# A change to a kernel

A Trainium2 kernel in Tile. Each change is traced through the code before it is run; then its result is given, and at the end why.

## The inputs

From the reference program:

~~~python
D_MODEL = 1024
BATCH = 1
SEQ = 256
DEPTH = 1
DEC_BATCH = 1
DEC_SEQ = 2048
PAST_LEN = 512
GRID_W = 64
N_HEADS = 4
HEAD_DIM = 64
V_DIM = 2 * HEAD_DIM
ATTN_WIDTH = N_HEADS * V_DIM
QK_WIDTH = N_HEADS * 2 * HEAD_DIM
N_FOUR_GROUPS = 4
FOUR_GROUP = 128
FOUR_WIDTH = N_FOUR_GROUPS * FOUR_GROUP
PROJ_WIDTH = 2 * QK_WIDTH + ATTN_WIDTH + FOUR_WIDTH
MIX_WIDTH = ATTN_WIDTH + FOUR_WIDTH
D_FF = 4 * D_MODEL
ROPE_BASE = 10000.0
ROPE_AXIS_DIM = HEAD_DIM // 2
Q_BLOCK = 128
EPS = 1e-6
kernel_name = "hybrid_diffattn_fnet_prefix_dit_step"
_drawn_inputs = setup_inputs
def setup_inputs(seed: int = 0) -> dict:
    key = jax.random.key(seed)
    ks = jax.random.split(key, 24)
    f32 = jnp.float32
    nrm = lambda k, shape, s: (jax.random.normal(k, shape, f32) * s)
    return {
        'x_prompt': nrm(ks[0], (BATCH, SEQ, D_MODEL), 1.0),
        'x_sample': nrm(ks[1], (DEC_BATCH, DEC_SEQ, D_MODEL), 1.0),
        'c': nrm(ks[2], (DEC_BATCH, D_MODEL), 1.0),
        'cache_k': nrm(ks[3], (DEC_BATCH, DEPTH, PAST_LEN, N_HEADS, 2, HEAD_DIM), 1.0),
        'cache_v': nrm(ks[4], (DEC_BATCH, DEPTH, PAST_LEN, N_HEADS, V_DIM), 1.0),
        'c_ctx': nrm(ks[5], (D_MODEL,), 1.0),
        'w_mod': nrm(ks[6], (DEPTH, D_MODEL, 6 * D_MODEL), 0.5 * D_MODEL ** -0.5),
        'b_mod': nrm(ks[7], (DEPTH, 6 * D_MODEL), 0.02),
        'norm1_g': 1.0 + nrm(ks[8], (DEPTH, D_MODEL), 0.02),
        'w_in': nrm(ks[9], (DEPTH, D_MODEL, PROJ_WIDTH), D_MODEL ** -0.5),
        'q_norm_g': 1.0 + nrm(ks[10], (DEPTH, HEAD_DIM), 0.02),
        'k_norm_g': 1.0 + nrm(ks[11], (DEPTH, HEAD_DIM), 0.02),
        'lambda_q1': nrm(ks[12], (DEPTH, HEAD_DIM), 0.1),
        'lambda_k1': nrm(ks[13], (DEPTH, HEAD_DIM), 0.1),
        'lambda_q2': nrm(ks[14], (DEPTH, HEAD_DIM), 0.1),
        'lambda_k2': nrm(ks[15], (DEPTH, HEAD_DIM), 0.1),
        'subln_g': 1.0 + nrm(ks[16], (DEPTH, V_DIM), 0.02),
        'w_four': nrm(ks[17], (DEPTH, N_FOUR_GROUPS, FOUR_GROUP, FOUR_GROUP), FOUR_GROUP ** -0.5),
        'w_out': nrm(ks[18], (DEPTH, MIX_WIDTH, D_MODEL), MIX_WIDTH ** -0.5),
        'norm2_g': 1.0 + nrm(ks[19], (DEPTH, D_MODEL), 0.02),
        'w1': nrm(ks[20], (DEPTH, D_MODEL, D_FF), D_MODEL ** -0.5),
        'w2': nrm(ks[21], (DEPTH, D_FF, D_MODEL), D_FF ** -0.5),
    }
def setup_inputs(seed=0):
    import zlib
    import numpy as np
    out = dict(_drawn_inputs(seed))
    spreads = {}
    factors = {'cache_k': 4.783,
     'cache_v': 4.024,
     'norm1_g': 3.117,
     'q_norm_g': 8.0,
     'k_norm_g': 2.759,
     'lambda_q1': 8.0,
     'lambda_k1': 3.667,
     'lambda_q2': 64.0,
     'lambda_k2': 8.0,
     'subln_g': 23.943,
     'norm2_g': 6.17}
    for name, (base, spread) in spreads.items():
        noise = np.random.default_rng([zlib.crc32(name.encode()), seed]).standard_normal(out[name].shape)
        drawn = base * np.exp(spread * noise) if base else spread * noise
        out[name] = __import__('jax').numpy.asarray(drawn.astype(out[name].dtype))
    for name, factor in factors.items():
        out[name] = (out[name] * factor).astype(out[name].dtype)
    return out
~~~

## The kernel

This version passes the check below. Parts that the changes do not touch are left out, as marked.

~~~python
import functools
import math
from contextlib import ExitStack
import numpy as np
import concourse.bass as bass
import concourse.tile as tile
from concourse import mybir
from concourse.masks import make_identity
F32 = mybir.dt.float32
F32R = mybir.dt.float32r
AF = mybir.ActivationFunctionType
ALU = mybir.AluOpType
# ... lines 13 to 27 left out
TSTEP, AVS = 5.2, 6
# ... lines 29 to 32 left out
def body(tc, a, out):
    nc = tc.nc
    ctx = ExitStack()
    with ctx:
# ... lines 37 to 162 left out
        def mod_T(pool, pps, xn, scale, shift0, s, nm, bufs=1):
            hT = pool.tile([P, KD, P], F32, tag="hT", name=f"hT{nm}", bufs=bufs)
            for b in range(2):
                pt = pps.tile([P, 4, P], F32, tag="pt", name=f"pt{nm}_{b}")
# ... lines 167 to 256 left out
                pt = pp.tile([P, 4, P], F32, tag="pt", name=f"pt{nm}")
# ... lines 258 to 357 left out
                    pt0 = [pp.tile([P, 4, P], F32, tag="pt", name=f"pta0_{b}") for b in range(2)]
# ... lines 359 to 415 left out
                    pt1 = [pp.tile([P, 4, P], F32, tag="pt", name=f"pta1_{b}") for b in range(2)]
# ... lines 417 to 558 left out
        with ExitStack() as c2:
# ... lines 560 to 618 left out
            def even_odd(n, t):
                d, T = DD[n], n // P // 2
                ps = pp.tile([P, 512], F32, tag="y", name=f"rev{n}_{t}", bufs=3)
                nc.tensor.matmul(ps, jm, d[2 * T - 1 - t], start=True, stop=False)
                nc.tensor.matmul(ps, kn if t == 0 else k0, d[(2 * T - t) % (2 * T)], start=False, stop=True)
# ... lines 624 to 626 left out
                if t == 0:
                    V.tensor_copy(o[0:1, :], d[T][0:1, :])
# ... lines 629 to 701 left out
                        prep(2)
                last_put = put(2048)
                for n, (ea, ma, eb, mb), w, p in (
                        ("p", (lambda: PR, "c256", lambda: PR, "s256"), 256, put_prompt),
                        ("e", (lambda: EO[512, "e"], "c1024", lambda: EO[512, "o"], "s1024"), 256, put(1024)),
                        ("f", (lambda: EO[256, "e"], "c512", lambda: EO[256, "o"], "s512"), 128, put(512)),
                        ("l", (lambda: S3, "c256", lambda: S3, "s256"), 256, put(256))):
                    for g in range(4):
                        nA = ab(g, 0, ea(), MT[ma], w, n)
                        nB = ab(g, 1, eb(), MT[mb], w, n)
                        last_put(*pend)
                        last_put, pend = p, (g, nA, nB)
                        if n == "p" and g == 0:
                            k_store(0, NK[0] // P - 1, parts[0])
                        if n == "e" and g == 0:
                            q_store(LAST, parts[1])
                        prep(1)
                last_put(*pend)
            c2.close()
            right.close()
        kv_even = ExitStack()
        WOUT, LASTO, MIX0 = [], [], []
        c3o = ExitStack()
        with ExitStack() as c3_:
            aks = [kv_even.enter_context(tc.tile_pool(name="a_ke", bufs=1, side="right", reuse_waits="tile")),
                   c3_.enter_context(tc.tile_pool(name="a_ko", bufs=1, side="right", reuse_waits="tile"))]
            at = c3_.enter_context(tc.tile_pool(name="a_t", bufs=2, reuse_waits="tile"))
            ap = c3_.enter_context(tc.tile_pool(name="a_p", bufs=5, reuse_waits="tile"))
            kp = c3_.enter_context(tc.tile_pool(name="a_kp", bufs=1, reuse_waits="tile"))
            pPO = c3o.enter_context(tc.tile_pool(name="a_po", bufs=1, space=PSUM, reuse_waits="tile"))
            pS = c3_.enter_context(tc.tile_pool(name="a_ps", bufs=1, space=PSUM, reuse_waits="tile"))
            PCUT = 1024
            @functools.cache
            def PRO():
                return pPO.tile([P, 512], F32, tag="po", name="po")
            class Head:
                def __init__(self, s, h):
                    self.s, self.h, self.nm = s, h, f"{'sp'[s]}{h}"
                    self.nk = NK[s]
                    self.nkt, self.nbk = self.nk // P, (self.nk + 511) // 512
                    self.ng = (NS, NP)[s] // 256
                    self.tok0 = (NP, 0)[s] // P
                    self.hc = slice(h * P, h * P + P)
                def load_k(self):
                    ak = self.ak = kp if self.s else aks[self.h % 2]
                    self.KS = []
                    for m in range(2):
                        t = ak.tile([P, self.nk], F32R, tag=f"KS{m}_{self.s}", name=f"KS{m}{self.nm}")
                        nc.sync.dma_start(f32(t), kd[self.s][self.h, m])
                        self.KS.append(t)
                def load_v(self):
                    s, h, ak = self.s, self.h, self.ak
                    self.V = ak.tile([P, self.nkt, 2, P], F32R, tag=f"V_{s}", name=f"V{self.nm}")
                    nc.sync.dma_start(f32(self.V), vd[s][h])
                    self.vf = {}
                    if not s:
                        for kb in FULL:
                            t = ak.tile([P, 2, P], F32, tag=f"vf{kb}", name=f"vf{kb}{self.nm}")
                            r = (kb - 4) * P
                            nc.sync.dma_start(t, vs[r:r + 2 * P, self.hc].rearrange("(t p) e -> p t e", p=P))
                            self.vf[kb] = t
            class Group:
                def __init__(self, hd, g):
                    self.hd, self.g, self.nm = hd, g, f"{hd.nm}_{g}"
                    self.S, self.mx, self.sm, self.p0, self.p1, self.tot = {}, {}, {}, {}, {}, {}
                    self.pt, self.A = {}, {}
                    self.po, self.half = None, []
                    self.nmul = 0
                    self.edge = 20 * g - 1 if hd.h == hd.s == 0 and g < 2 else None
                    self.last = hd.h == H - 1 and g == NS // 256 - 1
                    self.drain = hd.h == H - 1 and g == NS // 256 - 2
                def qload(self):
                    self.Q = at.tile([P, 2, 2, 256], F32R, tag="Q", name=f"Q{self.nm}", bufs=3)
                    nc.sync.dma_start(f32(self.Q), qd[self.hd.s][self.hd.h, self.g])
                    self.op = aks[0] if self.last else at
                    self.s0e = self.op.tile([P, 2], F32, tag="s0e", name=f"s0e{self.nm}", bufs=1 if self.last else 6)
                def bank(self, nm, tag):
                    if self.edge is not None:
                        self.edge += 1
                        n = self.edge % (7 if self.last or self.drain else 8)
# ... lines 782 to 788 stand in the diff
                    if m == 0 and b == 0:
                        nm = f"{self.nm}_{j}"
                        self.mx[j] = at.tile([P, 2, 8], F32, tag="mx", name=f"mx{nm}", bufs=4)
                        self.sm[j] = at.tile([P, 2, 8], F32, tag="smx", name=f"sm{nm}", bufs=4)
                        self.tot[j] = at.tile([P, 4], F32, tag="tot", name=f"tot{nm}", bufs=4)
                    w = min(512, self.hd.nk - b * 512)
                    S = self.bank(f"S{self.nm}_{j}_{m}_{b}", "S")
                    for x in range(2):
                        nc.tensor.matmul(S[:, :w], self.Q[:, x, m, j * P:j * P + P], self.hd.KS[m][:, b * 512:b * 512 + w],
                                         start=(x == 0), stop=(x == 1))
                    self.S[j, m, b] = S[:, :w]
                def rowmax(self, j, m, b):
                    nc.vector.tensor_reduce(self.mx[j][:, m, b:b + 1], self.S[j, m, b], axis=AX.X, op=ALU.max)
                def comb(self, j, m):
                    nc.vector.tensor_reduce(self.mx[j][:, m, 6:7], self.mx[j][:, m, 0:self.hd.nbk], axis=AX.X, op=ALU.max, negate=True)
                def exp(self, j, m, b):
                    nk, nm = self.hd.nk, f"{self.nm}_{j}"
                    c0 = b * 512
                    S = self.S.pop((j, m, b))
                    w = S.shape[1]
                    if m == 0:
                        if b == 0:
                            self.p0[j] = ap.tile([P, nk], F32, tag="P0", name=f"P0{nm}")
                        dst = self.p0[j][:, c0:c0 + w]
                    else:
                        x = int(c0 >= PCUT)
                        if (j, x) not in self.p1:
                            self.p1[j, x] = at.tile([P, min(nk, (PCUT, 2560 - PCUT)[x])], F32, tag=f"P1{x}_{self.hd.s}", name=f"P1{nm}_{x}")
                        dst = self.p1[j, x][:, c0 - x * PCUT:c0 - x * PCUT + w]
                    nc.scalar.activation(dst, S, AF.Exp, bias=self.mx[j][:, m, 6:7], accum_out=self.sm[j][:, m, b:b + 1])
                def combine(self, j):
                    nk, tot = self.hd.nk, self.tot[j]
                    nc.vector.tensor_reduce(tot[:, 0:2], self.sm[j][:, :, 0:self.hd.nbk], axis=AX.X, op=ALU.add)
                    nc.vector.reciprocal(tot[:, 2:3], tot[:, 1:2])
                    nc.gpsimd.tensor_scalar(tot[:, 3:4], tot[:, 0:1], tot[:, 2:3], nlam, op0=ALU.mult, op1=ALU.mult)
                    nc.gpsimd.tensor_scalar(self.s0e[:, j:j + 1], tot[:, 0:1], tot[:, 0:1], EPS, op0=ALU.mult, op1=ALU.mult)
                    for x in range(2):
                        lo, hi = (512 if j and self.last else 0, PCUT)[x], min(nk, (PCUT, 2560)[x])
                        if hi <= lo:
                            continue
                        p = self.p1[j, x][:, lo - x * PCUT:hi - x * PCUT]
                        d = self.p0[j][:, lo:hi]
                        nc.gpsimd.tensor_scalar(p, p, tot[:, 3:4], 0.0, op0=ALU.mult, op1=ALU.add)
                        nc.gpsimd.tensor_add(d, d, p)
                def combine_v(self, j):
                    d = self.p0[j][:, 0:512]
                    nc.vector.scalar_tensor_tensor(d, self.p1[j, 0][:, 0:512], self.tot[j][:, 3:4], d, op0=ALU.mult, op1=ALU.add)
                def tr(self, kb):
                    if not kb:
                        self.edge = -1 if self.last else None
                    if self.drain and kb == 10:
                        self.edge = -1
                    pt = self.bank(f"pt{self.nm}_{kb}", "pt")
                    for t in range(2):
                        for j in range(2):
                            c = (t * 2 + j) * P
                            nc.tensor.transpose(pt[:, c:c + P], self.p0[j][:, (kb + t) * P:(kb + t + 1) * P], ident)
                    self.pt[kb] = pt
                def ah(self, kb):
                    full = kb in self.hd.vf
                    t = at.tile([P, 512], F32 if full else F32R, tag="af" if full else "ah", name=f"ah{self.nm}_{kb}", bufs=2 if full else 4)
                    (nc.vector.tensor_copy if self.drain and kb == FULL[0] else nc.scalar.copy)(t, self.pt[kb])
                    self.A[kb] = [t]
                def al(self, kb):
                    t = at.tile([P, 512], F32R, tag="al", name=f"al{self.nm}_{kb}", bufs=4)
                    nc.vector.tensor_sub(t, self.pt[kb], f32(self.A[kb][0]))
                    self.A[kb].append(t)
                def mul(self, kb):
                    if self.po is None:
                        self.po = PRO()
                    A = self.A.pop(kb)
                    for t in range(2):
                        c = slice(t * 256, t * 256 + 256)
                        first = self.nmul == 0
                        self.nmul += 1
                        last = self.nmul == self.hd.nkt
                        if len(A) == 1:
                            x = P if kb in self.half and not t else 0
                            nc.tensor.matmul(self.po[:, x:256], self.hd.vf[kb][:, t, :], A[0][:, t * 256 + x:t * 256 + 256], start=first, stop=last)
                        else:
# ... lines 869 to 934 left out
            ev = []
            def add(t, fn, *args):
                ev.append((t, len(ev), fn, args))
            T = TSTEP
            u = T / 5.0
            def load_wout():
                ak = aks[0]
                wv = a["w_out"][0].rearrange("(k p) n -> p k n", p=P)
                ts = [ak.tile([P, NK[0]], F32R, tag=f"KS{m}_0", name=f"wout{m}") for m in range(2)]
                ts.append(ak.tile([P, NK[0] // P, 2, P], F32R, tag="V_0", name="wout2").rearrange("p t x e -> p (t x e)"))
                for n, k in ((0, 0), (0, 1), (1, 2), (1, 3), (2, 4), (2, 5), (2, 6), (2, 7)):
                    w = f32(ts[n])[:, k % 2 * D:k % 2 * D + D] if n < 2 else f32(ts[n])[:, (k - 4) * D:(k - 3) * D]
                    nc.sync.dma_start(w, wv[:, k, :])
                    WOUT.append(w)
                MIX0.extend((f32(ts[0])[:, 2 * D:2 * D + 512], f32(ts[2])[:, 4 * D:5 * D].rearrange("p (k t) -> p k t", t=P)))
                nc.sync.dma_start(MIX0[1][:, 4:8, :], four[:, 0:P].rearrange("(k p) t -> p k t", p=P))
            def mix0_load():
                nc.sync.dma_start(MIX0[0], att[0])
            def mix0_tr(gr):
                MIX0.append(gr.bank("pmx0", "pt"))
                for k in range(4):
                    nc.tensor.transpose(MIX0[2][:, k * P:k * P + P], MIX0[0][:, k * P:k * P + P], ident)
            def mix0_copy():
                nc.scalar.activation(MIX0[1][:, 0:4, :].rearrange("p k t -> p (k t)"), MIX0[2], AF.Copy, scale=cols[:, 96:97])
            for h in range(H):
                hd, hp = Head(0, h), Head(1, h)
                base = h * 32 * T
                add(base - 18 * T + 0.7 if h else -3.04 * T, hd.load_k)
                add(base - 14 * T + 0.7 if h else 0.9 * T, hd.load_v)
                add(base + 2 * T + 0.7, hp.load_k)
                add(base + 2 * T + 0.71, hp.load_v)
                gp = Prompt(hp, 0)
                G = [base + (AVS + 4 * g) * T for g in range(8)]
                add(G[1] - 3 * T, gp.qload)
                for j in range(2):
                    for m in range(2):
                        for t, fn in ((0.4, gp.scores), (0.85, gp.rowmax), (2.7, gp.exp)):
                            add(G[1 + 2 * j + m] + t * u, fn, j, m)
                    add(G[2 + 2 * j] + 8 * u, gp.combine, j)
                for t, fn, *args in ((0.25, gp.tr, 0), (0.9, gp.ah), (1.4, gp.al), (15.4, gp.mul, 0), (17.0, gp.mul, 1),
                                     (20.85, gp.o3), (39.5, gp.o4), (40.2, gp.o5), (40.6, gp.o6)):
                    add(G[5] + (t - 5 if h == H - 1 and t > 30 else t) * u, fn, *args)
                for g in range(hd.ng):
                    gr = Group(hd, g)
                    add(base - (4 if h or g > 1 else 3) * T + 0.6 * u if base else -3.03 * T, gr.qload)
                    for st in range(4):
                        j, m = divmod(st, 2)
                        t0 = base + st * T
                        for b in range(hd.nbk):
                            add(t0 - T + (0.76 + 0.66 * b) * u, gr.fill, j, m, b)
                            add(t0 - T + (1.26 + 0.66 * b) * u, gr.rowmax, j, m, b)
                            add(t0 + 0.66 * b * u, gr.exp, j, m, b)
                        add(t0 - 0.45 * u, gr.comb, j, m)
                        if m:
                            add(t0 + (4.5 if gr.last and j else 5.9) * u, gr.combine, j)
                            if gr.last and j:
                                add(t0 + T + 5.3 * u, gr.combine_v, j)
                    kbs = list(range(0, hd.nkt, 2))
                    for q in range(4):
                        w = base + (AVS + q) * T
                        if q % 2 == 0:
                            order = [kbs.pop(0) for _ in range(2)]
                            tr_t, ah_t, al_t = [0.9, 2.2], [3.3, 3.8], [4.6, 5.2]
                        else:
                            order = [kbs.pop(0) for _ in range(3)]
                            tr_t, ah_t, al_t = [0.9, 2.2, 3.86], [3.3, 3.8, 4.4], [None, 4.6, 5.2]
                        for n, kb in enumerate(order):
                            add(w + tr_t[n] * u, gr.tr, kb)
                            add(w + (2.0 if gr.drain and kb == FULL[0] else ah_t[n]) * u, gr.ah, kb)
                            if al_t[n]:
                                add(w + al_t[n] * u, gr.al, kb)
                            add(w + T + (3.9 + 0.01 * n) * u, gr.mul, kb)
                            if q == 3 and not n:
                                add(w + 3.95 * u, gr.mul_part, kb)
                    w = base + (AVS + 5) * T + 1.0 * u
                    for t, fn in ((0, gr.o1), (0.4, gr.o2), (0.75 if gr.last else 4.25, gr.o3), (8.5, gr.o4), (9.2, gr.o5), (9.6, gr.o6)):
                        if gr.last and t:
                            LASTO.append(fn)
                        else:
                            add(w + t * u, fn)
# ... lines 1015 to 1022 stand in the diff
        ORDER = (1, 6, 2, 7, 5, 4, 3)
        NF = DFF // P // 2
        w1s = a["w1"][0].rearrange("(k p) f -> p k f", p=P)
        RAW, HR = {}, {}
        def bf(q):
            b, f = divmod(q, NF)
            return b, (NF - 1 - f if b % 2 else f)
        def raw(nm, src):
            t = ms1.tile([P, 512], F32, tag="raw", name=nm, bufs=8)
            nc.sync.dma_start(t.rearrange("p (k f) -> p k f", f=src.shape[-1]) if len(src.shape) == 3 else t, src)
            return t
        def w_load(q):
            RAW[q] = {}
            for n in range(2):
                c0 = n * (DFF // 2) + bf(q)[1] * P
                for m in range(2):
                    nm = f"a{n + 1}{m + 1}"
                    RAW[q][nm] = raw(f"{nm}_{q}", w1s[:, 4 * m:4 * m + 4, c0:c0 + P])
        def hr_load(nm, src):
            t = ms1.tile([P, 4, 384], F32, tag="hr", name=nm, bufs=3)
            nc.sync.dma_start(t, src)
            return t
        def h_load(b, p):
            HR[b, p] = hr_load(f"hr{b}_{p}", hop[p][b])
        OPB, AHEAD = 9, 6
        PO = (1, 2, 6, 7, 5, 3, 4)
        w2s = a["w2"][0].rearrange("(n k p) o -> p n k o", p=P, k=16)
        TR, TO, SR, SO, own = {}, {}, {}, {}, {}
        def op(nm, shared=True):
            if shared:
                return [ms2.tile([P, 512], F32R, tag=f"op{x}", name=f"op{x}{nm}", bufs=OPB) for x in "hl"]
            return [own["wk"].tile([P, 512], F32R, tag=f"t{x}", name=f"t{x}{nm}", bufs=16 + AHEAD - OPB) for x in "hl"]
        def t_load(n):
            p, k = PO[n // 16], n % 16
            TR[n] = []
            for rc in {1: (11,), 2: (21,), 3: (22,), 5: (0,), 7: (1,), 6: (2,), 4: (2, 21)}[p]:
                r, c = divmod(rc, 10)
                src = w2s[:, r - 1, k, (c - 1) * 512:c * 512] if r else tsum[k][:, c]
                TR[n].append(raw(f"b{rc}_{n}", src))
        def t_prep(n):
            src, *more = TR.pop(n)
            for t in more:
                nc.vector.tensor_sub(src, src, t)
            hi, lo = op(f"T{n}", n % (16 + AHEAD) < OPB)
            nc.scalar.copy(hi, src)
            nc.vector.tensor_sub(lo, src, f32(hi))
            TO[n] = hi, lo
        def s_load(m):
            i, r = divmod(m, 12)
            b, c = divmod(r, 4)
            SR[m] = hr_load(f"sr{m}", sop[PO[i]][b][:, 4 * c:4 * c + 4, :])
        def s_prep(m):
            src = SR[m // 2][:, m % 2 * 2:m % 2 * 2 + 2, :]
            pool, bufs = (ms2s, 2) if m % 3 < 2 else (own["t6"], 1)
            hi, lo = (pool.tile([P, 2, 384], F32R, tag=f"s{x}", name=f"s{x}{m}", bufs=bufs) for x in "hl")
            nc.scalar.copy(hi, src)
            nc.vector.tensor_sub(lo, src, f32(hi))
            SO[m] = hi, lo
        LEAD = 4
        NQ = 3 * NF
        TSETS = [b * NF + q for b, q0, w in ((0, 4, 5), (1, 1, 6), (2, 1, 5)) for q in range(q0, q0 + 2 * w, 2)]
        ITEMS = []
        for q in range(NQ):
            ITEMS += [(q, 1), (q, 6)] + ([(q - 1, 3)] if q else []) + [(q, 2), (q, 7), (q, 5), (q, 4)]
        ITEMS.append((NQ - 1, 3))
        def wset(q):
            return q - 1 if q and q % NF == 0 else q
        WO5, HO, LO, hp = {}, {}, [], {}
        LEFT = {1: "a11", 2: "a12", 3: "s4", 4: "a22", 5: "s1", 6: "s2", 7: "s3"}
        def w_cast(n):
            if n < len(ITEMS):
                q, p = wset(ITEMS[n][0]), ITEMS[n][1]
                if (q, p) not in WO5:
                    WO5[q, p] = op(f"W{q}_{p}")
                    nc.scalar.copy(WO5[q, p][0], RAW[q][LEFT[p]])
                    LO.append((q, p))
        def w_low():
            for q, p in LO:
                hi, lo = WO5[q, p]
                nc.vector.tensor_sub(lo, RAW[q][LEFT[p]], f32(hi))
# ... lines 1103 to 1146 left out
        with c3o, ExitStack() as c4, ExitStack() as c4x, ExitStack() as c4w:
            tm = c4.enter_context(tc.tile_pool(name="o_m", bufs=2, reuse_waits="tile"))
            wl1 = c4.enter_context(tc.tile_pool(name="o_wl", bufs=1, reuse_waits="tile"))
            t4 = c4.enter_context(tc.tile_pool(name="o_t", bufs=2, reuse_waits="tile"))
# ... lines 1151 to 1219 left out
            def finish(i):
# ... lines 1221 to 1231 left out
                T = [t4.tile([P, 4, P], F32, tag="ht", name=f"ht{n}_{t}", bufs=6) for n in range(4)]
                nc.gpsimd.tensor_sub(T[0], b12, b11)
                nc.gpsimd.tensor_sub(T[1], b22, T[0])
                nc.gpsimd.tensor_sub(T[2], b22, b12)
                nc.gpsimd.tensor_sub(T[3], T[1], b21)
                for p, src in ((1, b11), (6, T[1]), (2, b21), (7, T[2]), (5, T[0]), (4, T[3]), (3, b22)):
# ... lines 1238 to 1314 left out
        with c5r, ExitStack() as c5:
# ... lines 1316 to 1393 left out
            FIN = {}
# ... lines 1395 to 1423 left out
            def fin_sums(n):
                b11, b21, b12, b22 = FIN["a"][:, 0], FIN["a"][:, 1], FIN["h"][:, 0:4, :], FIN["h"][:, 4:8, :]
                if n == 0:
                    T = FIN["T"] = flat("tf").rearrange("p (n k t) -> p n k t", n=3, t=P)
                    nc.vector.tensor_sub(T[:, 0], b12, b11)
                    nc.vector.tensor_sub(T[:, 1], b22, T[:, 0])
                else:
                    T = FIN["T"]
                    nc.vector.tensor_sub(b12, b22, b12)
                    nc.vector.tensor_sub(T[:, 2], T[:, 1], b21)
                    FIN["t"] = ((5, T[:, 0]), (6, T[:, 1]), (7, b12), (4, T[:, 2]), (3, b22))
# ... lines 1435 to 1673 left out
~~~

## The check

Each version is built for the chip and then run in the instruction-level simulator with its race detector on. The run must end, and the outputs must be finite and agree with the reference within bounds. A version can fail by a data race, a semaphore race, a deadlock, NaN or inf, wrong values, a read of memory that it has not written, or a refusal by the build. The simulator fills memory that was never written with NaN and refuses most reads of bytes that still belong to an earlier tile. Tile gives a tile its slot at its first write; tiles of one tag take their slots in the order in which the code first writes them, while other ready work may be reordered; a deadlock over slots is found when the kernel is built. The race detector takes semaphore waits and drains, with what follows from them, as order. Queue order serves between TensorE's matmuls and transposes, except in the row-tile case below; on another engine it does not order a compute instruction's write after an earlier compute instruction's read, whatever the distance. It also counts as data races, when nothing orders them, two engines on one PSUM bank and 32-partition quadrant, reads included; two matmuls from different row tiles of one tiling mode into one bank and quadrant; and two Pool instructions in which different Q7 cores both read or both write the same 16 partitions, the cores being counted from each operand's start partition. A wait on an engine's compute instruction covers its earlier compute instructions. Most reads of SBUF or PSUM bytes last written under another tensor's name are refused, padding included.

## Change 1, to the kernel above

~~~diff
--- before.py
+++ after.py
@@ -782,7 +782,7 @@
                         if n == 7:
                             return PRO()
                         tag = "pt" if n > 4 else "S"
-                    if self.g == 1 and self.edge == 29:
+                    if self.g == 1 and self.edge == 31:
                         self.edge = None
                     return pS.tile([P, 512], F32, tag=tag, name=nm, bufs=5 if tag == "S" else 2)
                 def fill(self, j, m, b):
@@ -1015,8 +1015,8 @@
                     base += 4 * T
             add(base - 16 * T, load_wout)
             add(base + T + 0.7 * u, mix0_load)
-            add(base + (AVS - 3) * T + 3.88 * u, mix0_tr, gr)
-            add(base + (AVS - 3) * T + 4.45 * u, mix0_copy)
+            add(base + (AVS - 1) * T + 3.88 * u, mix0_tr, gr)
+            add(base + (AVS - 1) * T + 4.45 * u, mix0_copy)
             with tc.manual_schedule():
                 for _, _, fn, args in sorted(ev, key=lambda e: (e[0], e[1])):
                     fn(*args)
~~~

### Trace

1. The diff, hunk by hunk.
 - Hunk 1: in `Group.bank`, `self.edge == 29` becomes `self.edge == 31`. It decides which group 1 score blocks use tag "S" (5 bufs), tag "pt" (2 bufs) or the single `PRO()` bank.
 - Hunk 2: `mix0_tr` and `mix0_copy` move from `(AVS - 3) * T` to `(AVS - 1) * T`. This moves one `bank` call of the last group and its copy into `MIX0[1]`.

2. Counts. `kbs` is consumed as 2+3+2+3 = 10 pairs, so nkt = 20, nk = 2560 and nbk = 5. Each group makes 20 fills. For h = 0, `20 * g - 1` gives group 0 edges 0..19 and group 1 edges 20..39. T = 5u.

3. When does the new test fire? At edge 31, n = 31 % 8 = 7, and `if n == 7: return PRO()` returns above the test. At the next call edge is 32. So `self.edge == 31` is never seen there, and the rotation runs on to edge 39. Before, edge 29 (n = 5) reached the test and edges 30..39 all used "S". Now 30 is pt, 31 PRO, 32..36 S, 37 and 38 pt, 39 PRO.

4. Is `PRO()` safe? Edge 31 is j=1, m=0, b=1: filled at 5T+1.42u, read by `exp` at 6T+0.66u. Edge 39 is filled at 6T+3.40u and read by `exp` at 7T+2.64u. Group 0's first `mul` comes at 7T+3.9u. All uses are of one tile in this order, so tracked dependencies cover them. This closes.

5. Is "S" safe? Fills 32..36 reuse the slots of 24..28. Fill 32 at 5T+2.08u follows exp 24 at 4T+2.64u; fill 36 at 6T+1.42u follows exp 28 at 5T+1.98u. This closes.

6. Does "pt" with `bufs=2` survive group 0's transposes, which start at w = 6T? The first writes in time order are:
 - fill 29 at 4T+3.40u, exp at 5T+2.64u;
 - fill 30 at 5T+0.76u, exp at 6T;
 - `tr(0)` at 6T+0.9u, read by `ah` at 6T+3.3u and `al` at 6T+4.6u;
 - fill 37 (st=3, b=2) at 6T+2.08u, `rowmax` at 2.58u, exp at 7T+1.32u;
 - `tr(2)` at 6T+2.2u;
 - fill 38 at 6T+2.74u, `rowmax` at 6T+3.24u.
 `tr(0)` and fill 37 find slots whose readers precede them. `tr(2)` finds both slots held, by `tr(0)` and by fill 37.

7. Can either slot come free ahead of `tr(2)`? Fill 37's slot needs `exp(1,1,2)`, whose bias is `self.mx[j][:, m, 6:7]` from `comb` at 7T-0.45u. `comb` reduces `0:self.hd.nbk`, including fill 38's maximum. Fill 38 follows `tr(2)` on TensorE and follows it in tag "pt". That slot is closed into a cycle.

8. The slot of `tr(0)` needs `nc.vector.tensor_sub` in `al(0)` at 6T+4.6u. Ahead of it in VectorE's traced order stands fill 38's `rowmax` at 6T+3.24u, which needs fill 38, which stands behind `tr(2)` on TensorE. The Trainium skill on PSUM gives VectorE's queue as strict FIFO, so VectorE waits at that `rowmax`: rowmax 38 → fill 38 → `tr(2)` → `al(0)` → rowmax 38. This is a cycle if the traced order is kept. The events are emitted under `with tc.manual_schedule():`, sorted by time, so the order is the written one. Its implementation is not printed; were VectorE work freely reordered, `al(0)` could go ahead, so this branch rests on that block keeping the order.

9. Was the old version free of this? There, edge 29 was the last borrowed pt, released at 5T+2.64u. `tr(0)` and `tr(2)` then held two free slots, and fills 30..39 were on "S". The constant 29 is what ended the borrowing before the transposes.

10. Hunk 2. The last group resets `self.edge` to -1 at `tr(0)` and counts modulo 7. The ten transposes take edges 0..9 by base+5T+3.86u. `mix0_tr` at base+5T+3.88u is edge 10, n = 3, tag "S", in place of edge 5, "pt". The earlier holder of the slot it takes is a transpose already read by `ah`/`al` two steps before. `mix0_load` at base+T precedes it, and `mix0_copy` follows by 0.57u. The destination `MIX0[1]` is filled in chunks 0:4 by this copy and 4:8 by the DMA. No fault shows; the left-out `o` functions are not judged.

11. Forecast: the moved threshold sits on an index that returns early, so group 1 keeps borrowing pt banks after group 0 begins transposing. Two slots cannot serve `tr(0)`, fill 37 and `tr(2)`, and the builder should find the slot cycle. The remaining doubt is whether the manual schedule permits reordering.

Verdict before the run: it deadlocks (chance of passing: 6 in 100).

### Result

The version deadlocked.

~~~text
DeadlockException: Deadlock detected!
Tile Qs0_3_6006 (needed by I-6007, InstDMACopy from kernel.py::775) is waiting for a slot of tag 'Q' of pool 'a_t' (bufs=3); all of that tag's slots are held by Qp0_0_5929, Qs0_1_5709, Qs0_2_5813.
Tile pts0_0_2_5908 (needed by I-5909, InstMatmult from kernel.py::845) is waiting for a slot of tag 'pt' of pool 'a_ps' (bufs=2); all of that tag's slots are held by Ss0_1_1_1_2_5905, pts0_0_0_5885.
If the tiles on a line above must be live at the same time, raise bufs= for their tag or give some of them another tag.
  line 1669, in kernel: with tile.TileContext(nc, schedule_with_timeline_sim=True) as tc:
~~~

## Trying a fix

Steps 3, 7 and 8 found this fault. `pts0_0_2` is group 0's `tr(2)`. Its tag "pt" has `bufs=2`, held by `Ss0_1_1_1_2`, which is fill 37, and by `pts0_0_0`, which is `tr(0)`. The test on `self.edge == 31` must run ahead of `return PRO()`. The waiting load `Qs0_3` is knock-on.

~~~diff
--- before.py
+++ after.py
@@ -780,9 +780,9 @@
                         self.edge += 1
                         n = self.edge % (7 if self.last or self.drain else 8)
+                        if self.g == 1 and self.edge == 31:
+                            self.edge = None
                         if n == 7:
                             return PRO()
                         tag = "pt" if n > 4 else "S"
-                    if self.g == 1 and self.edge == 31:
-                        self.edge = None
                     return pS.tile([P, 512], F32, tag=tag, name=nm, bufs=5 if tag == "S" else 2)
                 def fill(self, j, m, b):
~~~

Edge 31 now ends the borrowing and still returns `PRO()`. Fills 32 to 39 use "S", each after the exp that frees its slot. The last borrowed "pt" tiles are fills 29 and 30, read by 5T+2.64u and 6T, before `tr(0)` at 6T+0.9u. `PRO()` is read by 6T+0.66u, long before group 0's first `mul`. The remaining risk is the later `mix0_tr`, whose bank falls in "S" beside left-out code, and which the deadlock may have hidden. Chance of passing: 88 in 100.

The patched version passed the check.

The run confirms that the reset at edge 31 removes the slot cycle: the version now builds, and it passes in the simulator, not on a chip. The patch cures the fault, adds no order beyond need and gives up nothing of the change. By the same times the constant 30 in the old place should do too, since 30 % 8 = 6 reaches the test, but edge 31 would then use "S"; that was not run. "is knock-on" is only likely. The moved `mix0_tr` was never run alone.

## Why change 1 failed

The deciding rule, from the message and the check's description: a tile waits until a slot of its tag is free, tiles of one tag are first written in the written order, and a cycle of such waits is found when the kernel is built. Before the change, 29 % 8 = 5 reached the test, so the borrowing of "pt" ended with a tile released before group 0's first transpose.

On a chip. The build stops while the instructions are being ordered, so no program exists and nothing reaches a chip.

The trace in hindsight. Steps 6 to 8 decided it, with step 3 giving the reason that the reset is skipped. The result settles that the build finds no order out of the cycle, the doubt left in steps 8 and 11. The message does not say which release of `tr(0)` was blocked, so the VectorE branch of step 8 stays likely; it rested on the unseen workings of `tc.manual_schedule()`. The patched version bears out step 4 for edge 31 only, since edge 39 no longer uses `PRO()`, and it ran with the later `mix0_tr` of step 10, in which no fault showed.

To carry over. When a threshold on a rotating bank counter is changed, check that the new value reaches the test at all, since an early return for one residue can skip it. Then list the tag's holders when the next user starts.
